# A change to a kernel

A Trainium2 kernel in Tile. Each change is traced through the code before it is run; then its result is given, and at the end why.

## The inputs

From the reference program:

~~~python
D_MODEL = 1024
BATCH = 1
SEQ = 256
DEPTH = 2
GRID_W = 64
CTX_LEN = 256
N_MIXERS = 2
N_HEADS = 16
N_KV_HEADS = 4
HEAD_DIM = D_MODEL // N_HEADS
GROUP = N_HEADS // N_KV_HEADS
Q_DIM = N_HEADS * HEAD_DIM
KV_DIM = N_KV_HEADS * HEAD_DIM
WINDOW = 128
BLOCK = 128
ROPE_THETA = 10000.0
ROPE_QUARTER = HEAD_DIM // 4
CONV_WIDTH = 3
D_FF = 2816
N_MOD = 9
RMS_EPS = 1e-6
NEG_INF = -1e30
HALF_STEP = 0.5
kernel_name = 'hybrid_shortconv_swa_macaron_dit'
_drawn_inputs = setup_inputs
def setup_inputs(seed: int = 0) -> dict:
    key = jax.random.key(seed)
    ks = jax.random.split(key, 16)
    n_conv = (DEPTH + 1) // N_MIXERS
    n_attn = DEPTH // N_MIXERS
    def w(k, shape, fan_in, gain=1.0):
        return gain * fan_in ** -0.5 * jax.random.normal(k, shape, jnp.float32)
    return {
        'x': jax.random.normal(ks[0], (BATCH, SEQ, D_MODEL), jnp.float32),
        'c': jax.random.normal(ks[1], (BATCH, D_MODEL), jnp.float32),
        'ctx': jax.random.normal(ks[2], (BATCH, CTX_LEN, D_MODEL), jnp.float32),
        'c_ctx': jax.random.normal(ks[3], (D_MODEL,), jnp.float32),
        'w_mod': w(ks[4], (DEPTH, D_MODEL, N_MOD * D_MODEL), D_MODEL, 0.5),
        'b_mod': 0.02 * jax.random.normal(ks[5], (DEPTH, N_MOD * D_MODEL), jnp.float32),
        'norm_g': 1.0 + 0.05 * jax.random.normal(ks[6], (DEPTH, 6, D_MODEL), jnp.float32),
        'ffn_w_gu': w(ks[7], (DEPTH, 2, D_MODEL, 2 * D_FF), D_MODEL),
        'ffn_w_down': w(ks[8], (DEPTH, 2, D_FF, D_MODEL), D_FF),
        'conv_w_in': w(ks[9], (n_conv, D_MODEL, 3 * D_MODEL), D_MODEL),
        'conv_w': w(ks[10], (n_conv, CONV_WIDTH, D_MODEL), CONV_WIDTH),
        'conv_w_out': w(ks[11], (n_conv, D_MODEL, D_MODEL), D_MODEL),
        'attn_w_qkv': w(ks[12], (n_attn, D_MODEL, Q_DIM + 2 * KV_DIM), D_MODEL),
        'attn_w_o': w(ks[13], (n_attn, Q_DIM, D_MODEL), Q_DIM),
        'attn_sink': 0.5 * jax.random.normal(ks[14], (n_attn, N_HEADS), jnp.float32),
    }
def setup_inputs(seed=0):
    import zlib
    import numpy as np
    out = dict(_drawn_inputs(seed))
    spreads = {}
    factors = {'attn_sink': 8.0}
    for name, (base, spread) in spreads.items():
        noise = np.random.default_rng([zlib.crc32(name.encode()), seed]).standard_normal(out[name].shape)
        drawn = base * np.exp(spread * noise) if base else spread * noise
        out[name] = __import__('jax').numpy.asarray(drawn.astype(out[name].dtype))
    for name, factor in factors.items():
        out[name] = (out[name] * factor).astype(out[name].dtype)
    return out
~~~

## The kernel

This version passes the check below. Parts that the changes do not touch are left out, as marked.

~~~python
from contextlib import ExitStack
import numpy as np
import concourse.bass as bass
import concourse.bacc as bacc
import concourse.tile as tile
from concourse import mybir
from concourse.bass_utils import run_bass_kernel_spmd
from concourse.masks import make_identity
F32 = mybir.dt.float32
F32R = mybir.dt.float32r
BF16 = mybir.dt.bfloat16
AF = mybir.ActivationFunctionType
ALU = mybir.AluOpType
AX = mybir.AxisListType
P = 128
D = 1024
KT = D // P
S = 256
N = 2 * S
DFF = 2816
FT = DFF // P
CHUNKS = {0: ((0, 7), (7, 14), (14, 22)), 2: ((0, 7), (7, 14), (14, 22)), 3: ((0, 6), (6, 14), (14, 22))}
SEVEN = {3: 4}
POOLED = (3, 4, 5)
HQ, HKV, HD = 16, 4, 64
GRID_W = 64
EPS = 1e-6
SLOT = 8
RING = 8
DOTS = [0, 3, 4, 5]
PAIRS = [1, 2, 6, 7]
ORDER = "ddwxzwdwdwswdwwsddwdss"
START = "c0 d000 d010 c1 d001 r0 d011 s0 r1 p0 s1 r2 p1 n04 d301 n06 n10 r3 n02 n00 n14 r4 d310 h0 t0 d400 r5 . d401 h1 d311 n12 d300 d411 h2 d410 . h3 r6 d500 r7 d510 h4 . t1 d501 d511 . n16 h5 h6 . h7 . . ."
RAW = 6
TAIL = [[[(0, 1), (2, 3), (4, 5), (6, 7)], [(0,), (1,), (2,), (3,), (4,), (5,), (6,), (7,)]], [[(0, 1), (2,), (3,), (4,), (5,), (6,), (7,)], [(0,), (1,), (2,), (3,), (4,), (5,), (6,), (7,)]], [[(0, 1), (2, 3), (4,), (5,), (6,), (7,)], [(0, 1), (2, 3), (4,), (5,), (6,), (7,)]], [[(0, 1), (2, 3), (4,), (5,), (6,), (7,)], [(0,), (1,), (2,), (3,), (4,), (5,), (6,), (7,)]]]
HEADS = [[[], []], [[(0, 1), (2,), (3,)], [(0,), (1,), (2,), (3,)]], [[(0, 1), (2,), (3,)], [(0,), (1,), (2,), (3,)]], [[], []]]
CONV_HEAD = 2
AT_TAIL = [(2.34, 3.97, 15.14, 16.36), (2.26, 3.97, 15.49, 17.43), (2.59, 3.6, 14.42, 17.25), (2.03, 2.96, 12.85, 16.35)]
AT_HEAD = [(2.1, 4.38, 12.64, 12.75), (3.64, 4.86, 13.86, 15.27), (3.45, 5.01, 14.82, 16.43), (1.54, 2.67, 12.39, 14.05)]
NMODS = (7, 6, 15)
PACE = 1
QUERIES = [(0, 1), (2, 3), (4,), (5,)]
LATE = 16
TURN = 3
SPARE = (0, 1, 0, 1, 0)
ATT = "s0 q6 s0 q7 x0 p s1 p s1 t00 x1 s2 r0 t01 t02 r1 s2 t03 v00 s3 v01 t10 t11 v02 s3 t12 v03 t13 v10 v11 t20 v12 s4 t21 v20 s4 v13 t22 t23 s5 t30 v21 s5 t31 v22 v30 v23 t32 t33 s6 t40 v31 s6 t41 v40 v32 o000 o001 t42 v41 v33 t43 o002 s7 t50 t51 o003 v50 v42 v43 s7 t52 t60 o010 v51 t53 t61 v52 v60 o011 t62 v53 t70 v61 t71 v62 t72 v70 t63 o012 v71 v63 t73 o013 v72 v73 o100 o101 o102 o103"
EXPT = 1
SCALE = "VAAG"
POOL = {0, 256, 2, 3, 1, 259, 260, 263, 264, 147, 148, 155, 156, 163, 165, 169, 170, 173, 176, 177, 178, 179, 54, 56, 58, 60, 61, 64, 68, 71, 72, 78, 91, 92, 94, 95, 223, 97, 99, 230, 103, 104, 233, 106, 235, 108, 236, 240, 114, 243, 245, 246, 247, 248, 249, 255}
X = slice(0, S)
Z = slice(S, N)
ALL = slice(0, N)
MODS = [(0, 1, 1), (0, 0, 1), (0, 2, 1), (0, 4, 1), (0, 3, 1), (0, 5, 1), (0, 7, 1), (0, 6, 1), (0, 8, 1),
        (1, 1, 1), (1, 0, 1), (1, 2, 1), (1, 4, 1), (1, 3, 1), (1, 5, 0), (1, 7, 0), (1, 6, 0), (1, 8, 0)]
def q_perm():
    heads = []
    for t in range(8):
        p, j = divmod(t, 4)
        heads += [8 * p + j, 8 * p + 4 + j]
    return np.concatenate([np.arange(h * HD, (h + 1) * HD) for h in heads])
def tiles_of(w):
    k, m = w.shape
    return w.reshape(k // P, P, m // P, P).transpose(2, 0, 1, 3)
def slots_of(seq):
    n = seq.shape[0]
    return seq.reshape(n // SLOT, SLOT, P, P).transpose(0, 2, 1, 3).reshape(n // SLOT, P, SLOT * P)
def halves_of(w):
    k = w.shape[0] // P
    return w.reshape(k // 2, 2, P, 2, 512).transpose(3, 0, 2, 1, 4).reshape(k, P, D)
def ffn_slots(w_gu, w_down, chunks, seven=FT):
    gu = tiles_of(w_gu)
    dn = tiles_of(w_down)
    out = []
    for a, b in chunks:
        c = min(max(a, seven), b)
        if a < c:
            out.append(slots_of(np.stack([gu[a:c], gu[FT + a:FT + c]], 1).reshape(-1, P, P)))
        for m in range(c, b, 2):
            for f, k in ((FT, 0), (0, 0), (0, 4), (FT, 4)):
                out.append(slots_of(gu[f + m:f + m + 2, k:k + 4].reshape(-1, P, P)))
        out.append(slots_of(dn[:, a:b].reshape(-1, P, P)))
    return out
def lay_out(i):
    f = np.float32
    w = []
    w += ffn_slots(i["ffn_w_gu"][0, 0], i["ffn_w_down"][0, 0], CHUNKS[0])
    w[0][:4] = slots_of(w[0][:4].reshape(4, P, KT, P).transpose(2, 0, 1, 3).reshape(-1, P, P))
    ci = tiles_of(i["conv_w_in"][0]).reshape(3, 8, KT, P, P)
    w.append(slots_of(ci[[1, 2, 0]].transpose(1, 0, 2, 3, 4).reshape(-1, P, P)))
    w.append(slots_of(tiles_of(i["conv_w_out"][0]).reshape(-1, P, P)))
    w += ffn_slots(i["ffn_w_gu"][0, 1], i["ffn_w_down"][0, 1], CHUNKS[2])
    w += ffn_slots(i["ffn_w_gu"][1, 0], i["ffn_w_down"][1, 0], CHUNKS[3], SEVEN[3])
    qkv = i["attn_w_qkv"][0]
    pm = q_perm()
    q = slots_of(tiles_of(qkv[:, pm]).reshape(-1, P, P))
    v = qkv[:, D + 256:].reshape(2, 4, P, 256).transpose(0, 2, 1, 3).reshape(2, P, 1024)
    w += [q[:6], slots_of(tiles_of(qkv[:, D:D + 256]).reshape(-1, P, P)), v, q[6:]]
    w.append(halves_of(i["attn_w_o"][0][pm]))
    gu = tiles_of(i["ffn_w_gu"][1, 1]).reshape(2, FT, KT, P, P)
    w.append(slots_of(gu.transpose(1, 0, 2, 3, 4).reshape(-1, P, P)))
    w.append(halves_of(i["ffn_w_down"][1, 1]))
    wst = np.concatenate(w, 0)
    wm = i["w_mod"].reshape(2, D, 9, D).transpose(0, 2, 3, 1)
    wm = np.stack([wm[l, c] for l, c, _ in MODS]).reshape(len(MODS), KT, P, D)
    front = wm[:2].copy()
    wm[0] = front[:, DOTS].transpose(1, 0, 2, 3).reshape(KT, P, D)
    wide = front[:, PAIRS].reshape(2, 2, 2, P, KT, P).transpose(1, 4, 5, 0, 2, 3).reshape(2, 4, 2, P, 512)
    wm[1] = wide.transpose(0, 1, 3, 2, 4).reshape(KT, P, D)
    bm = i["b_mod"].reshape(2, 9, KT, P)
    bm = np.stack([bm[l, c] for l, c, _ in MODS]).transpose(2, 0, 1)
    ng = i["norm_g"].reshape(12, KT, P).transpose(2, 0, 1)
    cw = i["conv_w"][0].reshape(3, KT, P).transpose(2, 0, 1)
    xz = np.concatenate([i["x"][0], i["ctx"][0]], 0).reshape(N, KT, P).transpose(2, 1, 0)
    d = np.arange(HD)
    axis, half, quar = d // 32, (d // 16) % 2, d % 16
    tok = np.arange(S)
    inv = f(10000.0) ** (-(np.arange(16, dtype=f)) / f(16))
    pos = np.stack([(tok // GRID_W).astype(f), (tok % GRID_W).astype(f)])
    ang = pos[axis] * inv[quar][:, None]
    cos = np.tile(np.cos(ang), (2, 1)).astype(f)
    sin = np.tile(np.sin(ang), (2, 1)).astype(f)
    rot = np.zeros((P, P), f)
    for o in range(P):
        if half[o % HD] == 0:
            rot[o + 16, o] = -1.0
        else:
            rot[o - 16, o] = 1.0
    a = np.arange(P)
    m0 = np.where(a[None, :] <= a[:, None], 0.0, -1e30).astype(f)
    m1 = np.where(a[:, None] <= a[None, :], 0.0, -1e30).astype(f)
    cst = np.concatenate([cos, sin, cos * f(HD ** -0.5), sin * f(HD ** -0.5), rot, m0, m1], 1)
    cc = np.stack([i["c"].reshape(D), i["c_ctx"].reshape(D)])
    cp = cc.reshape(2, KT, P).transpose(2, 1, 0)
    vec = np.concatenate([cp.reshape(P, -1), bm.reshape(P, -1), ng.reshape(P, -1), cw.reshape(P, -1)], 1)
    arrays = dict(xz=xz, wst=wst, wmd=wm.reshape(-1, P, D), vec=vec, cst=cst, cc=cc.reshape(1, 2 * D),
                  snk=i["attn_sink"].reshape(1, HQ))
    return {k: np.ascontiguousarray(a) for k, a in arrays.items()}
CUTS = [(0, slice(0, 512)), (1, slice(0, 512)), (1, slice(0, S)), (1, slice(S, 512))]
class Kernel:
    def __init__(self, ctx, tc, a):
        self.tc, self.nc, self.a = tc, tc.nc, a
        nc = self.nc
        ent = ctx.enter_context
        self.cp = ent(tc.tile_pool(name="cp", bufs=1))
        self.ring = ent(tc.tile_pool(name="ring", bufs=RING))
        self.wk = ent(tc.tile_pool(name="wk", bufs=2))
        self.ps = ent(tc.tile_pool(name="ps", bufs=4, space=bass.MemoryType.PSUM))
        self.st = ent(tc.tile_pool(name="st", bufs=2, space=bass.MemoryType.PSUM))
        self.ut = ent(tc.tile_pool(name="ut", bufs=2, space=bass.MemoryType.PSUM))
        self.slot_at = 0
        self.slots = {}
        self.mod_at = 0
        self.mods = {}
        self.mod_due = None
        self.all_raw = 1 << 30
        self.late = ()
        cp = self.cp
        crow = []
        for v in range(2):
            t = self.ring.tile([1, D], F32, name="crow", tag="raw", bufs=RAW)
            nc.sync.dma_start(out=t, in_=a["cc"][:, v * D:(v + 1) * D])
            crow.append(t)
        nvec = a["vec"].shape[1]
        self.vec = cp.tile([P, nvec], F32, name="vec")
        nc.sync.dma_start(out=self.vec, in_=a["vec"])
        n0 = 2 * KT
        nb = n0 + len(MODS) * KT
        self.bm = lambda m: self.vec[:, n0 + m * KT:n0 + (m + 1) * KT]
        self.g = lambda l, j: self.vec[:, nb + (6 * l + j) * KT:nb + (6 * l + j + 1) * KT]
        self.cw = lambda j, m: self.vec[:, nb + 96 + j * KT + m:nb + 96 + j * KT + m + 1]
        self.xra = cp.tile([P, KT, N], F32, name="xr")
        self.xr = [self.xra[:, k] for k in range(KT)]
        self.one = cp.tile([P, 1], F32, name="one")
        nc.gpsimd.memset(self.one, 1.0)
        self.mean = cp.tile([P, 1], F32, name="mean")
        nc.gpsimd.memset(self.mean, 1.0 / D)
        self.mhalf = cp.tile([P, 2], F32, name="mhalf")
        nc.gpsimd.memset(self.mhalf, -0.5)
        self.ident = cp.tile([P, P], F32, name="ident")
        make_identity(nc, self.ident)
        self.sp = cp.tile([P, KT, 2], F32, name="sp")
        nc.scalar.activation(self.sp.rearrange("p k v -> p (k v)"), self.vec[:, 0:n0], AF.Silu)
        self.sc = [cp.tile([P, D], F32, name=f"sc{v}", tag=f"sc{v}") for v in range(2)]
        self.crow = crow
    def silu_rows(self, v):
        nc = self.nc
        for q in range(2):
            b = self.bank()
            nc.tensor.matmul(b, self.one[0:1, :].to_broadcast([1, P]), self.crow[v][:, q * 512:(q + 1) * 512], start=True, stop=True)
            nc.scalar.activation(self.sc[v][:, q * 512:(q + 1) * 512], b, AF.Silu)
    def load(self):
        nc, s = self.nc, self.slot_at
        spare = s >= self.all_raw and SPARE[s % 5] and not self.no_wmd[0] <= s < self.no_wmd[1]
        self.slot_at += 1
        raw = self.ring.tile([P, SLOT * P], F32, name="raw", **(dict(tag="wmd", bufs=2) if spare else dict(tag="raw", bufs=RAW)))
        sub = nc.gpsimd if s in POOL else nc.vector
        dma = nc.sync.dma_start(out=raw, in_=self.a["wst"][s])
        if s < 12:
            self.keep(dma)
        hi = self.ring.tile([P, SLOT * P], F32R, name="whi", tag="whi")
        lo = self.ring.tile([P, SLOT * P], F32R, name="wlo", tag="wlo")
        nc.scalar.activation(hi, raw, AF.Copy)
        d = sub.tensor_tensor(lo, raw, hi.bitcast(F32), ALU.subtract)
        if s in self.late:
            self.keep(d)
        return hi, lo
    def raw(self, s):
        assert s == self.slot_at, (s, self.slot_at)
        self.slot_at += 1
        raw = self.ring.tile([P, SLOT * P], F32, name="raw", tag="raw", bufs=RAW)
        self.nc.sync.dma_start(out=raw, in_=self.a["wst"][s])
        return raw
    def split(self, src, sub=None):
        hi = self.ring.tile([P, SLOT * P], F32R, name="whi", tag="whi")
        lo = self.ring.tile([P, SLOT * P], F32R, name="wlo", tag="wlo")
        self.nc.scalar.activation(hi, src, AF.Copy)
        (sub or self.nc.vector).tensor_tensor(lo, src, hi.bitcast(F32), ALU.subtract)
        return hi, lo
    def wslot(self, s):
        if s not in self.slots:
            assert s == self.slot_at, (s, self.slot_at)
            self.slots = {q: v for q, v in self.slots.items() if q > s - 12}
            self.slots[s] = self.load()
        return self.slots[s]
    def wtile(self, base, i):
        if base == 0 and i < 4 * KT:
            i = i % KT * 4 + i // KT
        s, j = divmod(i, SLOT)
        hi, lo = self.wslot(base + s)
        return hi[:, j * P:(j + 1) * P], lo[:, j * P:(j + 1) * P]
    def mod_fetch(self):
        m, j = divmod(self.mod_at, KT)
        self.mod_at += 1
        wt = self.ring.tile([P, D], F32, name="wmd", tag="wmd", bufs=2)
        self.nc.sync.dma_start(out=wt, in_=self.a["wmd"][m * KT + j])
        self.mod_due = (m, j, wt)
    def mod_step(self, last=False):
        nc = self.nc
        due = self.mod_due
        self.mod_due = None
        if not last:
            self.mod_fetch()
        if due is None:
            return
        m, j, wt = due
        l, c, both = MODS[m]
        if j == 0:
            self.mods[l, c] = [self.cp.tile([P, KT], F32, name=f"mod{l}_{c}_{v}") for v in range(1 + both)]
# ... lines 249 to 258 left out
    def dot(self, wt, v, b, out):
        junk = self.wk.tile([P, D], BF16, name="junk", tag="junk", bufs=1)
        self.keep(self.nc.vector.tensor_tensor_reduce(junk, wt, self.sc[v], 1.0, b, ALU.mult, ALU.add, out))
    def keep(self, inst):
        self.tc.stamp_issue_order_token(inst.ins, "kept")
    def mods_until(self, n):
        while self.mod_at < n * KT:
            self.mod_step()
        if self.mod_due is not None:
            self.mod_step(True)
    def rms_of(self, parts, keep=lambda i: i):
        nc = self.nc
        prb = self.st.tile([P, 512], F32, name="prb", tag="st")
# ... lines 272 to 276 left out
        ms = self.wk.tile([P, 2], F32, name="ms", tag="ms")
        keep(nc.vector.tensor_scalar(ms, pst, EPS, None, ALU.add))
        r = self.wk.tile([P, 2], F32, name="rr", tag="rr")
        nc.gpsimd.tensor_tensor(r, ms, self.mhalf, ALU.pow)
        return prb, r
    def spread(self, prb, r):
        for t in range(2):
            self.nc.tensor.transpose(prb[:, t * P:(t + 1) * P], r[:, t:t + 1].to_broadcast([P, P]), self.ident)
        return prb[:, :S]
    def half_bank(self):
        return self.ut.tile([P, 512], F32, name="ut", tag="ut")[:, :S]
    def new_h(self):
        self.h = [(self.cp.tile([P, N], F32R, name=f"hh{k}", tag=f"hh{k}"),
                   self.cp.tile([P, N], F32R, name=f"hl{k}", tag=f"hl{k}")) for k in range(KT)]
    def norms(self, v, y, parts, nxt):
# ... lines 292 to 297 left out
        for k in range(0, KT, 2):
            u = self.ut.tile([P, 512], F32, name="ut", tag="ut").rearrange("p (a s) -> p a s", a=2)
# ... lines 300 to 302 left out
            if k == 0:
                acc = sq = self.wk.tile([P, 2, S], F32, name="acc", tag="junk", bufs=1)
            else:
                sq = self.wk.tile([P, 2, S], F32, name="sq", tag="sq")
# ... lines 307 to 324 left out
    @staticmethod
    def weave(works, chain=None, at=()):
        at, t = list(at), 0.0
        for w in works:
            for us in w:
                t += us
                while at and t >= at[0]:
                    at.pop(0)
                    next(chain, None)
        for _ in chain or ():
            pass
    def groups(self, jobs, sl, rhs, base):
        nc = self.nc
        n = sl.stop - sl.start
        last = len(rhs) - 1
        for i, (rhi, rlo) in enumerate(rhs):
            for pt, w in jobs:
                whi, wlo = self.wtile(base, w + i)
                nc.tensor.matmul(pt[:, :n], whi, rhi[:, sl], start=i == 0, stop=False)
                nc.tensor.matmul(pt[:, :n], wlo, rhi[:, sl], start=False, stop=False)
                nc.tensor.matmul(pt[:, :n], whi, rlo[:, sl], start=False, stop=i == last)
            yield 3 * len(jobs) * n / 2350
    def bank(self):
        return self.ps.tile([P, 512], F32, name="mm", tag="mm")
    def hilo(self, pair, sl, src, sub=None, keep=False):
        hi, lo = pair
        self.nc.scalar.activation(hi[:, sl], src, AF.Copy)
        i = (sub or self.nc.vector).tensor_tensor(lo[:, sl], src, hi[:, sl].bitcast(F32), ALU.subtract)
        if keep:
            self.keep(i)
    def new_act(self, n):
        return [(self.cp.tile([P, N], F32R, name=f"ah{k}", tag=f"ah{k}"),
                 self.cp.tile([P, N], F32R, name=f"al{k}", tag=f"al{k}")) for k in range(n)]
    def new_y(self):
        return self.cp.tile([P, KT, N], F32, name="y", tag="y")
    def gate_up(self, sl, base, ms, act):
        nc = self.nc
        n = sl.stop - sl.start
        banks = [self.bank() for _ in range(2 * len(ms))]
        tiles = [(2 * m + q) * KT for m in ms for q in range(2)]
        if len(ms) == 1 and sl is ALL:
            for b, w in zip(banks, tiles):
                yield from self.groups([(b, w)], sl, self.h, base)
        else:
            for w in tiles:
                self.wtile(base, w)
            yield from self.groups(list(zip(banks, tiles)), sl, self.h, base)
        for i, m in enumerate(ms):
            pg, pu = banks[2 * i:2 * i + 2]
            sg = self.wk.tile([P, N], F32, name="sg", tag="tmp", bufs=4)
            nc.scalar.activation(sg[:, :n], pg[:, :n], AF.Silu)
            pr = self.wk.tile([P, N], F32, name="pr", tag="tmp", bufs=4)
            self.keep(nc.vector.tensor_mul(pr[:, :n], pu[:, :n], sg[:, :n]))
            self.hilo(act[m], sl, pr[:, :n], keep=True)
    def forms(self):
        nc, ring = self.nc, self.ring
        hf = self.cp.tile([P, KT, N], F32, name="hf", tag="y")
        for k in (4, 0, 5, 1, 6, 2, 7, 3):
            hi, lo = (t.bitcast(F32) for t in self.h[k])
            (nc.gpsimd if k % 4 in (1, 3) else nc.vector).tensor_tensor(hf[:, k], hi, lo, ALU.add)
        fx, fz, bx, bz = (hf[:, k:k + 4, h] for k in (0, 4) for h in (X, Z))
        tiles = [[ring.tile([P, 4, S], F32R, name="tf", tag=t) for t in ("whi", "wlo")] for _ in range(3)]
        front = [[t[:, Z] for t in self.h[k]] for k in range(4)]
        nc.vector.tensor_tensor(fx, fx, fz, ALU.subtract)
        nc.vector.tensor_tensor(fz, bz, fz, ALU.subtract)
        nc.scalar.activation(tiles[0][0], fz, AF.Copy)
        nc.vector.tensor_tensor(tiles[0][1], fz, tiles[0][0].bitcast(F32), ALU.subtract)
        nc.vector.scalar_tensor_tensor(bz, fx, -1.0, bz, ALU.mult, ALU.subtract)
        nc.scalar.activation(tiles[1][0], bz, AF.Copy)
        nc.vector.tensor_tensor(tiles[1][1], bz, tiles[1][0].bitcast(F32), ALU.subtract)
        for k, (hi, lo) in enumerate(front):
            nc.scalar.activation(hi, fx[:, k], AF.Copy)
            nc.vector.tensor_tensor(lo, fx[:, k], hi.bitcast(F32), ALU.subtract)
        nc.vector.scalar_tensor_tensor(bx, bz, -1.0, bx, ALU.mult, ALU.subtract)
        nc.scalar.activation(tiles[2][0], bx, AF.Copy)
        nc.vector.tensor_tensor(tiles[2][1], bx, tiles[2][0].bitcast(F32), ALU.subtract)
        t3, t2, t4 = ([(hi[:, k], lo[:, k]) for k in range(4)] for hi, lo in tiles)
        b11, b21, b22 = ([(hi[:, h], lo[:, h]) for hi, lo in self.h[k:k + 4]] for k, h in ((0, X), (4, X), (4, Z)))
        return b11, t3, t2, b21, [tuple(f) for f in front], t4, b22
    def pair(self, s, forms, act):
        nc = self.nc
        b11, t3, t2, b21, t1, t4, b22 = forms
        gp = lambda i: nc.gpsimd if i in POOLED else None
        def product(bank, w, rhs, first=False):
            hi, lo = w
            for m in range(2):
                out = bank[:, m * S:(m + 1) * S]
                for k in range(4):
                    c = slice((4 * m + k) * P, (4 * m + k + 1) * P)
                    rh, rl = rhs[k]
                    mm = lambda w, r, start=False, stop=False: nc.tensor.matmul(out, w, r, start=start, stop=stop, skip_group_check=True)
                    mm(hi[:, c], rh, start=first and m == 0 and k == 0)
                    mm(lo[:, c], rh)
                    mm(hi[:, c], rl, stop=k == 3)
        tmp = lambda name, tag, **kw: self.wk.tile([P, N], F32, name=name, tag=tag, **kw)
        a11 = self.raw(s)
        w = self.split(a11, gp(0))
        ba = self.bank()
        product(ba, w, b11, True)
        yield
        up = tmp("up", "tmp", bufs=4)
        nc.scalar.activation(up, ba, AF.Copy)
        a21 = self.raw(s + 1)
        s3 = self.ring.tile([P, SLOT * P], F32, name="raw", tag="raw", bufs=RAW)
        nc.vector.tensor_add(s3, a11, a21)
        w = self.split(s3, gp(1))
        a22 = self.raw(s + 2)
        nc.vector.tensor_add(a21, a21, a22)
        bb = self.bank()
        product(bb, w, t3, True)
        gz = tmp("gz", "tmp", bufs=4)
        nc.scalar.activation(gz, bb, AF.Copy)
        nc.vector.tensor_add(a11, a21, a11)
        w = self.split(a11, gp(2))
        product(ba, w, t2)
        gx = tmp("gx", "sq")
        nc.scalar.activation(gx, ba, AF.Copy)
        a12 = self.raw(s + 3)
        w = self.split(a12, gp(3))
        bc = self.bank()
        product(bc, w, b21, True)
        nc.vector.tensor_add(up, up, bc)
        w = self.split(a21, gp(4))
        product(ba, w, t1)
        nc.vector.tensor_add(gz, gz, ba)
        nc.scalar.activation(gz, gz, AF.Silu, scale=-1.0)
        w = self.split(a22, gp(5))
        product(bb, w, t4)
        nc.vector.tensor_add(gx, gx, bb)
        nc.scalar.activation(gx, gx, AF.Silu, scale=-1.0)
        nc.vector.tensor_add(a12, a11, a12)
        w = self.split(a12, gp(6))
        yield
        product(ba, w, b22)
        nc.vector.tensor_mul(up, up, gx)
        nc.vector.tensor_mul(gz, gz, ba)
        for m in range(2):
            c = slice(m * S, (m + 1) * S)
            for t, h in ((up, X), (gz, Z)):
                hi, lo = act[m]
                nc.scalar.activation(hi[:, h], t[:, c], AF.Copy)
                nc.vector.tensor_tensor(lo[:, h], t[:, c], hi[:, h].bitcast(F32), ALU.subtract)
    def project(self, sl, base, ms, nk, act, y, part, fin=None):
        banks = [self.bank() for _ in ms]
        assert len(act) == nk
        for m in ms:
            self.wtile(base, m * nk + nk - 1)
        yield from self.groups([(p, m * nk) for p, m in zip(banks, ms)], sl, act, base)
        for p, m in zip(banks, ms):
            self.projected(sl, p, m, y, part, fin)
    def projected(self, sl, p, m, y, part, fin):
        nc = self.nc
        n = sl.stop - sl.start
        ym = y[:, m, sl]
        if part in ("first", "only"):
            nc.scalar.activation(ym, p[:, :n], AF.Copy)
        else:
            self.keep(nc.vector.tensor_add(ym, ym, p[:, :n]))
        if part in ("last", "only"):
            parts, coef = fin
            if m == 0:
                parts.append(self.wk.tile([P, S], F32, name="accy", tag="accy0" if sl is X else "accy1", bufs=1))
                sq = parts[0]
            else:
                sq = self.wk.tile([P, S], F32, name="sqy", tag="sqy")
            nc.scalar.activation(sq, ym, AF.Square)
            if m > 0:
                nc.gpsimd.tensor_tensor(parts[0], parts[0], sq, ALU.add)
            nc.scalar.activation(ym, ym, AF.Copy, scale=coef[:, m:m + 1])
    def tail(self, l, j, base, nk, act, y, part, nxt):
        coef = self.mods[l, 3 * j + 2]
        parts = [[], []]
        self.new_h()
        works = [[self.project(sl, base, ms, nk, act, y, part, (parts[v], coef[v])) for ms in TAIL[3 * l + j][v]]
                 for v, sl in enumerate((X, Z))]
        self.weave(works[0])
        self.weave(works[1], self.norms(0, y, parts[0], nxt), AT_TAIL[3 * l + j])
        return self.norms(1, y, parts[1], nxt)
    def pacer(self, nmods, njobs):
        todo = nmods * KT - self.mod_at
        state = [0, 0]
        def pace(weight=1):
            state[0] += weight
            while state[1] < min(todo, -(-todo * state[0] // njobs)):
                self.mod_step()
                state[1] += 1
        return pace
    def ffn(self, l, j, nxt, nmods, pending):
        base = self.slot_at if pending else 0
        m0 = sum(map(len, HEADS[3 * l + j - 1][0])) if pending else 2
        pace = self.pacer(nmods, PACE * (22 - m0) + 16)
        forms = None
        for ci, (a, b) in enumerate(CHUNKS[3 * l + j]):
            nk = b - a
            if ci == 0 and not pending:
                start = self.start()
                next(start)
            act = self.new_act(nk)
            if ci > 0:
                m0 = 0
            elif pending:
                self.weave([self.gate_up(X, base, ms, act) for ms in HEADS[3 * l + j - 1][0]], pending, AT_HEAD[3 * l + j - 1])
                self.weave([self.gate_up(Z, base, ms, act) for ms in HEADS[3 * l + j - 1][1]])
            else:
                for _ in self.gate_up(ALL, base, range(m0), act):
                    next(start, None)
            seven = SEVEN.get(3 * l + j, FT) - a
            for m in range(m0, min(nk, seven)):
                self.weave([self.gate_up(ALL, base, [m], act)])
                pace(PACE)
            if seven < nk and forms is None:
                forms = self.forms()
            last = None
            for m in range(max(m0, seven), nk, 2):
                p = self.pair(base + 2 * m, forms, act[m:m + 2])
                next(p)
                for _ in last or ():
                    pass
                next(p)
                last = p
                pace(2 * PACE)
            for _ in last or ():
                pass
            base += 2 * nk
            y = y if ci else self.new_y()
            part = ("first", "mid", "last")[ci]
            if ci < 2:
                for m in range(KT):
                    self.weave([self.project(ALL, base, [m], nk, act, y, part)])
                    pace()
            else:
                self.mods_until(nmods)
                rest = self.tail(l, j, base, nk, act, y, part, nxt)
            base += nk
        return rest
    def row(self, coef, q, out):
        pt = self.st.tile([P, 512], F32, name="rt", tag="st")
        for j in range(4):
            k = 4 * q + j
            self.nc.tensor.transpose(pt[:, j * P:(j + 1) * P], coef[:, k:k + 1].to_broadcast([P, P]), self.ident)
        self.nc.scalar.activation(out, pt.rearrange("p (a s) -> p a s", a=2), AF.Copy)
    def token_major(self, b):
        self.xt[b] = [self.cp.tile([P, 512], F32, name="xt", tag=f"hh{4 + 2 * b + n}") for n in range(2)]
        for n in range(2):
            pt = self.st.tile([P, 512], F32, name="xp", tag="st")
            for j in range(4):
                self.nc.tensor.transpose(pt[:, j * P:(j + 1) * P], self.xr[4 * n + j][:, b * P:(b + 1) * P], self.ident)
            self.nc.vector.tensor_copy(self.xt[b][n], pt)
    def mean_square(self, src, ss, n):
        junk = self.wk.tile([P, 512], F32, name="sqt", tag="junk", bufs=1)
        self.nc.scalar.activation(junk[:, :src.shape[1]], src, AF.Square, scale=D ** -0.5, accum_out=ss[:, n:n + 1])
    def inv_rms(self, ss, keep=lambda i: i):
        ms = self.wk.tile([P, 1], F32, name="ms", tag="ms")
        keep(self.nc.vector.scalar_tensor_tensor(ms, ss[:, 0:1], EPS, ss[:, 1:2], ALU.add, ALU.add))
        if ss.shape[1] == 3:
            keep(self.nc.vector.tensor_add(ms, ms, ss[:, 2:3]))
        r = self.wk.tile([P, 1], F32, name="rr", tag="rr")
        self.nc.gpsimd.tensor_tensor(r, ms, self.mhalf[:, 0:1], ALU.pow)
        return r
    def part_of(self, n, bank, row, ss, y, keep=lambda i: i):
        self.mean_square(bank, ss, n)
        r = self.inv_rms(ss, keep) if n == 1 else None
        keep(self.nc.vector.tensor_mul(y.rearrange("p (a s) -> p a s", a=2), bank.rearrange("p (a s) -> p a s", a=2), row[n]))
        return r
    def last_part(self, product, banks, row, ss, y, keep=lambda i: i):
        for q in range(2):
            c = slice(q * S, (q + 1) * S)
            bank = banks[q][:, :S]
            product(bank, c)
            self.mean_square(bank, ss, 1 + q)
            if q == 1:
                r = self.inv_rms(ss, keep)
            keep(self.nc.vector.tensor_mul(y[:, c], bank, row[1][:, q]))
        return r
    def conv(self, l, nxt, nmods, pending):
        nc = self.nc
        base = self.slot_at
        act = self.new_act(KT)
        y = self.new_y()
        pace = self.pacer(nmods, KT - CONV_HEAD)
        def mix(sl, m, cg, u, b):
            n = sl.stop - sl.start
            nh = n // S
            cs = self.wk.tile([P, N], F32, name="sg", tag="tmp", bufs=4)
            nc.scalar.activation(cs[:, :n], cg[:, :n], AF.Copy)
            cu = self.wk.tile([P, nh, S + 2], F32, name="cu", tag="sq" if nh == 2 else "sqy")
            nc.vector.memset(cu[:, :, 0:S + 2:S + 1], 0.0)
            v3 = lambda t: t[:, :n].rearrange("p (h s) -> p h s", h=nh)
            nc.vector.tensor_mul(cu[:, :, 1:S + 1], v3(u), v3(cs))
            t = self.wk.tile([P, N], F32, name="pr", tag="tmp", bufs=4)
            nc.scalar.activation(v3(t), cu[:, :, 0:S], AF.Identity, scale=self.cw(0, m))
            nc.vector.scalar_tensor_tensor(v3(t), cu[:, :, 1:S + 1], self.cw(1, m), v3(t), ALU.mult, ALU.add)
            nc.vector.scalar_tensor_tensor(v3(t), cu[:, :, 2:S + 2], self.cw(2, m), v3(t), ALU.mult, ALU.add)
            nc.vector.tensor_mul(t[:, :n], b[:, :n], t[:, :n])
            self.hilo(act[m], sl, t[:, :n])
        def channel(sl, m):
            ps = [self.bank() for _ in range(3)]
            jobs = [(p, (3 * m + q) * KT) for q, p in enumerate(ps)]
            if sl is ALL:
                for q in jobs:
                    yield from self.groups([q], sl, self.h, base)
            else:
                for _, w in jobs:
                    self.wtile(base, w)
                yield from self.groups(jobs, sl, self.h, base)
            mix(sl, m, *ps)
        m0 = CONV_HEAD
        self.weave([channel(X, m) for m in range(m0)], pending, AT_HEAD[0])
        self.weave([channel(Z, m) for m in range(m0)])
        for m in range(m0, KT):
            self.weave([channel(ALL, m)])
            pace()
        base += 3 * KT
        self.mods_until(nmods)
        return self.tail(l, 1, base, KT, act, y, "only", nxt)
    def attention(self, pending):
        nc, cp, wk = self.nc, self.cp, self.wk
        base = self.slot_at
        act = [(cp.tile([P, N], F32R, name=f"ah{k}", tag=f"ah{k}"),
                cp.tile([P, N], F32R, name=f"al{k}", tag=f"al{k}")) for k in range(KT)]
        rt = self.ring.tile([P, 4, S], F32, name="rtab", tag="raw", bufs=RAW)
        nc.sync.dma_start(out=rt, in_=self.a["cst"][:, :4 * S].rearrange("p (a s) -> p a s", a=4))
        rtab = [rt[:, 0:2], rt[:, 2:4]]
        msk = wk.tile([P, 3 * P], F32, name="msk", tag="junk", bufs=1)
        nc.scalar.dma_start(out=msk, in_=self.a["cst"][:, 4 * S:])
        rot = wk.tile([P, P], F32, name="rot", tag="tmp", bufs=4)
        nc.scalar.activation(rot, msk[:, 0:P], AF.Copy)
        mib = wk.tile([P, 3 * P], BF16, name="mib", tag="tmp", bufs=4)
        mkb, idb = mib[:, :2 * P], mib[:, 2 * P:]
        nc.vector.tensor_copy(mkb, msk[:, P:])
        nc.vector.tensor_copy(idb, self.ident)
        snk = cp.tile([P, HQ], F32, name="snk")
        nc.scalar.dma_start(out=snk, in_=self.a["snk"].partition_broadcast(P))
        kt = []
        for i in range(2):
            t = cp.tile([P, 2, N], F32R, name="kt", tag=f"sc{i}")
            kt.append((t[:, 0], t[:, 1]))
        def rope(p, pair, tab):
            if next(odd) % 2:
                t, u = (wk.tile([P, S], F32, name=n, tag="sqy") for n in ("t1", "t3"))
            else:
                t, u = (lambda w: (w[:, 0], w[:, 1]))(wk.tile([P, 2, S], F32, name="t1", tag="tmp", bufs=4))
            nc.scalar.activation(t, p[:, X], AF.Copy)
            nc.gpsimd.tensor_tensor(u, t, tab[:, 0], ALU.mult)
            yield
            pr = self.bank()
            nc.tensor.matmul(pr[:, X], rot, t, start=True, stop=True)
            t2 = wk.tile([P, S], F32, name="t2", tag="accy0", bufs=1)
            nc.vector.tensor_mul(t2, pr[:, X], tab[:, 1])
            nc.gpsimd.tensor_tensor(u, u, t2, ALU.add)
            self.hilo(pair, X, u)
        self.all_raw = base
        self.no_wmd = (base + 10, base + 20)
        turning, odd = [], iter(range(1 << 30))
        def project(ts, sl, first, done):
            banks = [self.bank() for _ in ts]
            for i in range(len(ts)):
                self.wtile(base, (first + i) * KT)
            for i, us in enumerate(self.groups([(b, (first + j) * KT) for j, b in enumerate(banks)], sl, self.h, base)):
                if i == TURN and turning:
                    next(turning.pop(0), None)
                yield us
            for t, b in zip(ts, banks):
                done(t, b)
        def query(ts, first):
            def done(t, b):
                turning.append(rope(b, act[t], rtab[1]))
                next(turning[-1])
            return project(ts, X, first, done)
        def keyx(ts, first):
            def done(t, b):
                turning.append(rope(b, kt[t], rtab[0]))
                next(turning[-1])
            return project(ts, X, first, done)
        def keyz(ts, first):
            return project(ts, Z, first, lambda t, b: self.hilo(kt[t], Z, b[:, :S]))
# ... lines 701 to 703 left out
        while turning:
            next(turning.pop(0), None)
        base += 8
        vt = cp.tile([P, 2, 4, HKV, P], F32R, name="vt", tag="y")
# ... lines 708 to 713 left out
        for t in range(4):
# ... lines 715 to 725 left out
            if t == EXPT:
                nc.scalar.activation(wk.tile([P, 1], F32, name="tb", bufs=1), self.one, AF.Exp, scale=dh.bitcast(F32)[:, 0, 0:1])
# ... lines 728 to 730 left out
        def scores(i):
            p2, qb, jp = units[i]
            m4, s4, n4, es, r4 = (wk.tile([P, 4], F32, name=n, tag=n, bufs=3) for n in ("m4", "s4", "n4", "es", "r4"))
            pe = [None] * 4
            if i % 3 == 1:
                spare = [self.ring.tile([P, 2, 2, S], F32, name="pe", tag="wmd", bufs=2) for _ in range(2)]
            rows = [slice(e * HD, (e + 1) * HD) for e in range(2)]
            qs = slice(qb * P, (qb + 1) * P)
            for jj in range(2):
# ... lines 740 to 746 left out
                for e in range(2):
# ... lines 748 to 753 left out
                    elif i % 3 == 2:
                        pe[c] = cp.tile([P, 2, S], F32, name="pe", tag=f"hh{c}")
# ... lines 756 to 766 left out
            for c in range(4):
                if SCALE[c] == "A":
                    nc.scalar.activation(pe[c], pe[c], AF.Copy, scale=r4[:, c:c + 1])
                else:
                    eng = nc.gpsimd if SCALE[c] == "G" else nc.vector
                    eng.tensor_scalar(pe[c], pe[c], r4[:, c:c + 1], None, ALU.mult)
            soft[i] = pe
            turned[i] = []
            yield
        def turn(i, kc):
            pe = soft[i]
            tp = self.ut.tile([P, 512], F32, name="tp", tag="ut")
            for c in range(4):
                nc.tensor.transpose(tp[:, c * P:(c + 1) * P], pe[c][:, kc // 2, kc % 2 * P:(kc % 2 + 1) * P], self.ident)
            q = 2 * kc
            th = cp.tile([P, 512], F32R, name="th", tag=f"hl{q}")
            tl = cp.tile([P, 512], F32R, name="tl", tag=f"hl{q + 1}")
            self.hilo((th, tl), ALL, tp)
            turned[i].append((th, tl))
        def values(i, kc):
            p2, qb, jp = units[i]
            if kc == 0:
                po[i] = self.st.tile([P, 512], F32, name="po", tag="st")[:, :S]
# ... lines 790 to 801 left out
        base_o = base + 2
        def out(b, n, bank, part=None):
            for k in range(KT) if part is None else range(2 * part, 2 * part + 2):
                wh, wl = (w[:, k % 2 * 512:(k % 2 + 1) * 512] for w in self.wslot(base_o + 4 * n + k // 2))
                oh, ol = (w[:, S + b * P:S + (b + 1) * P] for w in act[k])
                nc.tensor.matmul(bank, oh, wh, start=k == 0, stop=False)
                nc.tensor.matmul(bank, oh, wl, start=False, stop=False)
                nc.tensor.matmul(bank, ol, wh, start=False, stop=k == KT - 1)
        st = wk.tile([P, 8], F32, name="ss", bufs=1)
        ss = [[st[:, 4 * b + 2 * i:4 * b + 2 * i + 2] for i in range(2)] for b in range(2)]
        ys = {}
        def out_part(b, n, bank, keep=lambda i: i):
            ys[b, n] = wk.tile([P, 512], F32, name="yt", tag="sq")
            return self.part_of(n, bank, rows[0], ss[b][0], ys[b, n], keep)
        def residual(b, r, keep=lambda i: i):
            for n in range(2):
                x = self.xt[b][n]
                keep(nc.vector.scalar_tensor_tensor(x, ys[b, n], r, x, ALU.mult, ALU.add))
                self.mean_square(x, ss[b][1], n)
            r = self.inv_rms(ss[b][1], keep)
            dg = wk.tile([P, P], F32, name="dgx", tag="sqy")
            keep(nc.vector.tensor_scalar(dg, self.ident, r, None, ALU.mult))
            return dg
        def modulate(dgs):
            a, sh = self.mods[1, 7][0], self.mods[1, 6][0]
            pts = [(self.ut, self.st)[q % 2].tile([P, 2, S], F32, name="hp", tag=("ut", "st")[q % 2]) for q in range(4)]
# ... lines 828 to 833 left out
            for k in range(KT):
# ... lines 835 to 837 left out
                u = wk.tile([P, S], F32, name="u", tag="sqy")
# ... lines 839 to 841 left out
        def late_query(t):
            self.weave([query((t,), t - 6)])
        def rope_step():
            if turning:
                next(turning.pop(0), None)
        def row(j):
            self.row(self.mods[1, (5, 8)[j // 2]][0], j % 2, rows[j // 2][j % 2])
        def out_step(b, n, part):
            if part == 0:
                banks[b, n] = self.bank()
            out(b, n, banks[b, n], part)
            if part == 3:
                r = out_part(b, n, banks[b, n])
                if n == 1:
                    dgs.append(residual(b, r))
# ... lines 857 to 862 left out
        hs = [cp.tile([P, N], F32R, name="h4", tag=f"hl{k}") for k in range(KT)]
# ... lines 864 to 877 left out
    def last_ffn(self, base, row):
        nc, cp, wk = self.nc, self.cp, self.wk
        act = []
        for m in range(FT):
            if m < 20:
                t = cp.tile([P, N], F32R, name="a4", tag=f"ah{m}" if m < 8 else f"al{m - 8}" if m < 16 else f"hh{m - 16}")
                act.append((t[:, :S], t[:, S:]))
            else:
                t = cp.tile([P, 2, S], F32R, name="a4", tag=f"sc{m - 20}")
                act.append((t[:, 0], t[:, 1]))
        yt = cp.tile([P, 2, 2, 512], F32, name="yt", tag="y")
# ... lines 889 to 891 left out
        st = wk.tile([P, 5], F32, name="ss", bufs=1)
        ss = [st[:, 0:2], st[:, 2:5]]
        def product(k, n, b, bank, c=slice(0, 512)):
            s = base + n * FT // 2 + k // 2
            wh, wl = (w[:, k % 2 * 512:(k % 2 + 1) * 512][:, c] for w in self.wslot(s))
            oh, ol = (w[:, b * P:(b + 1) * P] for w in act[k])
            nc.tensor.matmul(bank, oh, wh, start=k == 0, stop=False)
            nc.tensor.matmul(bank, oh, wl, start=False, stop=False)
            nc.tensor.matmul(bank, ol, wh, start=False, stop=k == FT - 1)
        def finish(b, r, cuts):
            for i, (n, c) in enumerate(cuts):
                x = self.xt[b][n][:, c]
                y = yt[:, b, n, c]
                if i < 2:
                    nc.vector.scalar_tensor_tensor(x, y, r, x, ALU.mult, ALU.add)
                else:
                    nc.scalar.activation(y, y, AF.Copy, scale=r)
                    nc.gpsimd.tensor_tensor(x, x, y, ALU.add)
                nc.sync.dma_start(out=self.a["out"][b * P:(b + 1) * P, n * 512 + c.start:n * 512 + c.stop], in_=x)
# ... lines 911 to 917 left out
        quarters = [self.bank(), self.st.tile([P, 512], F32, name="lb", tag="st")]
# ... lines 919 to 926 left out
        def rest(bank, c):
            for k in range(LATE, FT):
                product(k, 1, 1, bank, c)
        finish(1, self.last_part(rest, quarters, row, ss[1], yt[:, 1, 1]), CUTS[:1] + CUTS[2:])
    def start(self):
        nc = self.nc
        xn = self.new_y()
        b1 = self.cp.tile([P, KT, 1], F32, name="b1")
        nc.vector.tensor_scalar(b1[:, :, 0], self.bm(0), 1.0, None, ALU.add)
        sca = self.cp.tile([P, KT, 2], F32, name="sca")
        shi = self.cp.tile([P, KT, 2], F32, name="shi")
        self.new_h()
        def fetch(i, tag, bufs):
            wt = self.ring.tile([P, D], F32, name="wmd", tag=tag, bufs=bufs)
            self.keep(nc.sync.dma_start(out=wt, in_=self.a["wmd"][i]))
            return wt
        def fetch_late(i):
            for j in range(2):
                wt = self.cp.tile([P, 512], F32, name="wmq", tag=f"a{'hl'[j]}{i}")
                self.keep(nc.sync.dma_start(out=wt, in_=self.a["wmd"][KT + i, :, j * 512:(j + 1) * 512]))
                yield wt
# ... lines 948 to 967 left out
        def stats(v):
            h = (X, Z)[v]
            sq = [self.cp.tile([P, 2, S], F32, name="sq0", tag=f"a{'hl'[v]}{i}") for i in range(4)]
            for i in range(4):
                nc.scalar.activation(sq[i], self.xra[:, 2 * i:2 * i + 2, h], AF.Square)
            for i, q in ((0, 1), (2, 3), (0, 2)):
                keep(dve.tensor_add(sq[i], sq[i], sq[q]))
            keep(dve.tensor_add(sq[0][:, 0], sq[0][:, 0], sq[0][:, 1]))
            root[v] = self.rms_of([sq[0][:, 0]], keep)
        def spread(v):
            r = self.spread(*root[v])
            root[v] = r.rearrange("p (a s) -> p a s", a=1).to_broadcast([P, 2, S])
        def norm(v, k):
            h = (X, Z)[v]
            keep(dve.tensor_mul(xn[:, k:k + 2, h], self.xra[:, k:k + 2, h], root[v]))
        sums = {}
        def rows(a, b):
            for i in range(a, b):
                if i % KT == 0:
                    sums[i // KT] = self.ut.tile([P, 512], F32, name="ws", tag="ut")
                nc.tensor.matmul(sums[i // KT][0:2, :], self.sp[:, i % KT], wide[i], start=i % KT == 0,
                                 stop=i % KT == KT - 1)
        def turn(p):
            row = self.wk.tile([2, N], F32, name="row", tag="tmp", bufs=4)
            nc.scalar.activation(row, sums[p][0:2, :], AF.Copy)
            pt = self.st.tile([P, 512], F32, name="pt", tag="st")
# ... lines 994 to 1002 left out
        def dot(k, i, v):
            t, b = ((sca, b1[:, k]), (shi, self.bm(1)[:, k:k + 1]))[i]
            self.dot(dots[2 * DOTS.index(k) + i], v, b, t[:, k, v:v + 1])
            if i == 0:
                keep(dve.tensor_mul(t[:, k, v:v + 1], t[:, k, v:v + 1], self.g(0, 0)[:, k:k + 1]))
        def h(k):
            t = self.wk.tile([P, N], F32, name="sq", tag="sq")
            for v, sl in enumerate((X, Z)):
                nc.scalar.activation(t[:, sl], xn[:, k, sl], AF.Identity, scale=sca[:, k, v:v + 1],
                                     bias=shi[:, k, v:v + 1])
            self.hilo(self.h[k], ALL, t, keep=True)
# ... lines 1014 to 1021 left out
    def build(self):
        p = self.ffn(0, 0, (0, 1), NMODS[0], None)
        p = self.conv(0, (0, 2), NMODS[1], p)
        p = self.ffn(0, 2, (1, 0), NMODS[2], p)
        p = self.ffn(1, 0, (1, 1), 18, p)
        self.last_ffn(*self.attention(p))
        assert self.slot_at == self.a["wst"].shape[0], self.slot_at
        assert self.mod_at == len(MODS) * KT
def build(nc, shapes):
    a = {n: nc.dram_tensor("in_" + n, s, F32, kind="ExternalInput").ap() for n, s in shapes.items()}
    a["out"] = nc.dram_tensor("out_y", (S, D), F32, kind="ExternalOutput").ap()
    with tile.TileContext(nc, schedule_with_timeline_sim=True) as tc, ExitStack() as ctx:
        ctx.enter_context(tc.manual_schedule(engines={mybir.EngineType.PE}))
        Kernel(ctx, tc, a).build()
def kernel(**inputs):
    arrays = lay_out({k: np.asarray(v) for k, v in inputs.items()})
    nc = bacc.Bacc("TRN2", target_bir_lowering=False, num_devices=1, dynamic_dma_scratch_size=1024)
    build(nc, {n: v.shape for n, v in arrays.items()})
    r = run_bass_kernel_spmd(nc, [{"in_" + n: v for n, v in arrays.items()}], core_ids=[0])
    y = r.results[0]["out_y"]
    return y.reshape(1, S, D)
~~~

## The check

Each version is built for the chip and then run in the instruction-level simulator with its race detector on. The run must end, and the outputs must be finite and agree with the reference within bounds. A version can fail by a data race, a semaphore race, a deadlock, NaN or inf, wrong values, a read of memory that it has not written, or a refusal by the build. The simulator fills memory that was never written with NaN and refuses most reads of bytes that still belong to an earlier tile. Tile gives a tile its slot at its first write; tiles of one tag take their slots in the order in which the code first writes them, while other ready work may be reordered; a deadlock over slots is found when the kernel is built.

## Change 1, to the kernel above

~~~diff
--- before.py
+++ after.py
@@ -19,8 +19,8 @@
 N = 2 * S
 DFF = 2816
 FT = DFF // P
-CHUNKS = {0: ((0, 7), (7, 14), (14, 22)), 2: ((0, 7), (7, 14), (14, 22)), 3: ((0, 6), (6, 14), (14, 22))}
-SEVEN = {3: 4}
+CHUNKS = {0: ((0, 6), (6, 14), (14, 22)), 2: ((0, 6), (6, 14), (14, 22)), 3: ((0, 6), (6, 14), (14, 22))}
+SEVEN = {0: 6, 2: 4, 3: 4}
 POOLED = (3, 4, 5)
 HQ, HKV, HD = 16, 4, 64
 GRID_W = 64
@@ -83,12 +83,12 @@
 def lay_out(i):
     f = np.float32
     w = []
-    w += ffn_slots(i["ffn_w_gu"][0, 0], i["ffn_w_down"][0, 0], CHUNKS[0])
+    w += ffn_slots(i["ffn_w_gu"][0, 0], i["ffn_w_down"][0, 0], CHUNKS[0], SEVEN[0])
     w[0][:4] = slots_of(w[0][:4].reshape(4, P, KT, P).transpose(2, 0, 1, 3).reshape(-1, P, P))
     ci = tiles_of(i["conv_w_in"][0]).reshape(3, 8, KT, P, P)
     w.append(slots_of(ci[[1, 2, 0]].transpose(1, 0, 2, 3, 4).reshape(-1, P, P)))
     w.append(slots_of(tiles_of(i["conv_w_out"][0]).reshape(-1, P, P)))
-    w += ffn_slots(i["ffn_w_gu"][0, 1], i["ffn_w_down"][0, 1], CHUNKS[2])
+    w += ffn_slots(i["ffn_w_gu"][0, 1], i["ffn_w_down"][0, 1], CHUNKS[2], SEVEN[2])
     w += ffn_slots(i["ffn_w_gu"][1, 0], i["ffn_w_down"][1, 0], CHUNKS[3], SEVEN[3])
     qkv = i["attn_w_qkv"][0]
     pm = q_perm()
@@ -532,7 +532,7 @@
             for m in range(m0, min(nk, seven)):
                 self.weave([self.gate_up(ALL, base, [m], act)])
                 pace(PACE)
-            if seven < nk and forms is None:
+            if 3 * l + j in SEVEN and forms is None:
                 forms = self.forms()
             last = None
             for m in range(max(m0, seven), nk, 2):
~~~

### Trace

1. Hunks in order.
 - Constants: `CHUNKS` for FFN 0 and 2 go from 7/7/8 to 6/8/8; `SEVEN` gains 0: 6 and 2: 4. Touches weight slot contents, `act` sizes, which channels go through `pair`, tags `y`, `whi`, `wlo`, `raw`, `tmp`, `sq`, and `mm` banks.
 - `lay_out`: the two `ffn_slots` calls pass `SEVEN[0]` and `SEVEN[2]`.
 - `ffn`: `forms()` is called at the first chunk of any FFN in `SEVEN`, no longer when a chunk first has pairs.

2. Does the host layout match the device for FFN 0? Chunk (0,6): c = min(max(0,6),6) = 6, so 12·8 = 96 tiles = 12 slots, no pairs. Down: 8·6 = 48 tiles = 6 slots. Chunk (6,14): c = 6, `a < c` is false, four pairs of four slots = 16, then 8 down. Chunk (14,22): c = 14, again 16 + 8. Total 18+24+24 = 66, as before (21+21+24). On the device `base += 2 * nk` then `base += nk` gives 0, 12, 18, 34, 42, 58, 66. Pair m uses `base + 2 * m`: 18, 22, 26, 30. `raw` asserts `s == self.slot_at`, and four raws per pair satisfy it. The layout agrees, and conv still starts at slot 66, so the `POOL` numbers keep their later places.

3. Special order of the first slots: `w[0][:4]` takes 32 tiles = channels 0 and 1, and `w[0]` has 12 slots. `wtile` swaps only with `base == 0 and i < 4 * KT`; the first project has base 12. Unaffected.

4. FFN 2: c = 4 in chunk 0, 8 normal slots and one pair of 4, then 6. `m0` = len of `HEADS[1][0]` channels = 2+1+1 = 4, `seven` = 4. The single loop is empty, the pair loop is `range(4, 6, 2)`, at base + 8: matches. These are exactly the numbers of FFN 3 (`HEADS[2]`, also 4).

5. FFN 0 trips: `m0` = 2, singles m = 2..5, then `range(6, 6, 2)` is empty. Chunk 1: `seven` = 6 − 6 = 0, pairs at 0, 2, 4, 6. Chunk 2: `seven` = −8, `max(0,-8)` = 0, pairs again 0..6. No single channel follows a pair, which matters because `forms` overwrites `h[k][:, Z]` for k < 4 via `front`. All `gate_up` calls precede it in the code, and Tile tracks the WAR against those matmuls.

6. Would `hf`, tag `y` with one buffer, deadlock against the accumulating `y`? Under the old condition FFN 0 would call `forms` in chunk 1, while `y` lives to the tail. The third hunk moves it: `forms` runs at ci = 0, before `y = y if ci else self.new_y()`. Order on the tag in FFN 0 is `xn`, `hf`, `y`; `xn` is last read for `h`, which the gate_up matmuls need. `hf`'s readers end inside `forms`, so the slot frees before the first `projected` copy.

7. Ring slots: three `whi` and three `wlo` are held from `forms` to the last pair, leaving five of eight. In FFN 0 the chunk 0 project runs in between: each `project` of one m spans at most two slots (6 tiles over slots of 8). Each pair's splits are used in order. Enough remain.

8. PSUM: `pair` uses `ba`, `bb`, `bc`; the next pair's `ba` is the fourth `mm` bank, and the earlier pair finishes before the next takes `bb`. `start` only at m = 0, k = 0 clears the bank's bits, so the other half overwrites first, as the Trainium skill's PSUM page states. The m = 1 first matmul then finds clear bits. Later products accumulate without a clear.

9. Algebra, for the new use: a11·b11 feeds `up`, and the `t3`, `t2`, `b21`, `t1`, `t4` and `b22` products build the rest; `h[k]` halves X/Z and k 0–3/4–7 have the same meaning in every FFN. Host order (FT,0), (0,0), (0,4), (FT,4) comes from the same function. Nothing depends on l or j.

10. `act` tags: chunk 1 now uses ah7/al7, which `start` may use for `wmq`; first writes follow in code order, and those weights feed mods needed by the first gate_up. Parts of `start` are left out; the printed `start` lines name no chunk size.

11. Pacing: FFN 0 weights 4 + 8 + 8 + 16 = 36 = njobs; FFN 2: 2+8+8+16 = 34 = 22 − 4 + 16. `mods_until` covers the rest.

12. Space: no new tag; `tf` is 4 KiB like `whi`, and `hf` equals `y` in size. Engines: pooled subtraction is SBUF only.

13. Rounding: Winograd sums add some error in two more FFNs, still in hi/lo fp32 pieces; a modest growth, not closed by any line. Riskiest new access is `hf` on tag `y` in FFN 0, closed by the moved `forms` call. Forecast: it should pass; residual risk lies in tolerance and scheduling.

Verdict before the run: it passes the check (chance of passing: 85 in 100).

### Result

The version passed the check.

## Why change 1 passed

A near version deadlocked:

~~~text
DeadlockException: Deadlock detected!
Tile raw_1410 (needed by I-1411, InstDMACopy from kernel.py::211) is waiting for a slot of tag 'raw' (without tag= or offset=, a tile's tag is its name) of pool 'ring' (bufs=6); all of that tag's slots are held by raw_1126, raw_1159, raw_1161, raw_1167, raw_1228, raw_1343.
Tile hf_1093 (needed by I-1096, InstTensorTensor from kernel.py::384) is waiting for a slot of tag 'y' of pool 'cp' (bufs=1); all of that tag's slots are held by y_800.
[cut]
~~~

From that version to this one:

~~~diff
--- before.py
+++ after.py
@@ -533,5 +533,5 @@
                 self.weave([self.gate_up(ALL, base, [m], act)])
                 pace(PACE)
-            if seven < nk and forms is None:
+            if 3 * l + j in SEVEN and forms is None:
                 forms = self.forms()
             last = None
~~~

The place most easily broken is tag `y` of pool `cp`, which has one buffer. `forms` writes `hf` under that tag, and the accumulating `y` also uses it from `self.new_y()` until the tail's `norms`. In FFN 0, `SEVEN[0]` is 6 and the first chunk has `nk` 6, so `seven < nk` is false there and first true in chunk 1, where `seven` is 0 and `nk` is 8. By then `y` already holds its first partial sums.

The near version's run shows the result: `hf_1093` waits for tag `y`, held by `y_800`. That `y` cannot be released before later projects have added to it. They need `act`, which the pairs write from operands that `forms` makes out of `hf`. The `raw` wait in the message is likely the weight loads backing up behind the stalled pairs.

The line `if 3 * l + j in SEVEN and forms is None:` calls `forms` at chunk 0, before `y = y if ci else self.new_y()`. All readers of `hf` are inside `forms`, so the slot is free for `y`. FFN 2 and FFN 3 have `seven` 4 against `nk` 6 and get `forms` in chunk 0 under either condition. The rule, one slot per buffer given at first write in code order, is the checker's as stated; the cycle comes from the message and the code.

The trace in hindsight. The forecast was right, and step 6 decided it: "Under the old condition FFN 0 would call `forms` in chunk 1, while `y` lives to the tail" is the near version's deadlock, named before its message was shown. Recounted: the slots 0, 12, 18, 34, 42, 58, 66, the pacing sums 36 and 34, five of eight ring slots left, and 4 KiB for `tf` all hold. Step 10 rested partly on left-out lines of `start`. Step 7 counted `whi` and `wlo` but not the six `raw` buffers; the pass settles that they suffice. It also settles the tolerance doubt of step 13 in the simulator; accuracy and timing on a chip were not run.

To carry over. When a change moves the first use of a scratch tile that shares a one-buffer tag with a long-lived accumulator, work out in which loop trip the guard first becomes true, and check that this is before the accumulator's first write.
